# A change to a kernel

A Trainium2 kernel in Tile. Each change is traced through the code before it is run; then its result is given, and at the end why.

## The inputs

From the reference program:

~~~python
D_MODEL = 1024
BATCH = 1
SEQ = 4096
DEPTH = 1
N_META = 16
LRU_WIDTH = 1024
LRU_HEADS = 8
LRU_BLOCK = LRU_WIDTH // LRU_HEADS
CONV_WIDTH = 4
LRU_C = 8.0
RET_HEADS = 8
RET_QK_DIM = 64
RET_V_DIM = 128
RET_QK_WIDTH = RET_HEADS * RET_QK_DIM
RET_WIDTH = RET_HEADS * RET_V_DIM
CHUNK = 128
ROPE_BASE = 10000.0
MIX_WIDTH = LRU_WIDTH + RET_WIDTH
SPLIT_SIZES = (LRU_WIDTH, LRU_WIDTH, RET_QK_WIDTH, RET_QK_WIDTH, RET_WIDTH, RET_WIDTH)
IN_WIDTH = sum(SPLIT_SIZES)
EPS = 1e-6
kernel_name = 'hymba_style_rglru_retention_hybrid'
_first_inputs = setup_inputs
_narrow_inputs = setup_inputs
~~~

The reference program's inputs, by name, type and shape:

~~~text
x: float32 [1, 4096, 1024]
meta_tokens: float32 [16, 1024]
norm_gain: float32 [1, 1024]
w_in: float32 [1, 1024, 5120]
conv_w: float32 [1, 4, 1024]
conv_b: float32 [1, 1024]
w_rg: float32 [1, 8, 128, 128]
b_rg: float32 [1, 1024]
w_ig: float32 [1, 8, 128, 128]
b_ig: float32 [1, 1024]
lru_lambda: float32 [1, 1024]
ret_norm_gain: float32 [1, 1024]
w_out: float32 [1, 2048, 1024]
final_norm_gain: float32 [1024]
~~~

## The kernel

This version passes the check below.

~~~python
import math
from contextlib import ExitStack
import numpy as np
import concourse.bass as bass
import concourse.tile as tile
from concourse import mybir
from concourse._compat import with_exitstack
F32 = mybir.dt.float32
F32R = mybir.dt.float32r
AF = mybir.ActivationFunctionType
ALU = mybir.AluOpType
PSUM = bass.MemoryType.PSUM
DRAM = bass.MemoryType.DRAM
P = 128
D = 1024
KT = D // P
SEQ = 4096
NM = 16
NT = SEQ // P
HEADS = 8
QK = 64
VD = 128
EPS = 1e-6
LW = 1024
TB = 512
NBIG = 28
@with_exitstack
def hybrid_kernel(ctx: ExitStack, tc: tile.TileContext, xa, x, meta, w_in, w_out,
                  w_rg, w_ig, vecs, fgain, trig, trigm, mask, dec, ident, out):
    nc = tc.nc
    store = nc.sync
    cpool = ctx.enter_context(tc.tile_pool(name="const", bufs=1))
    big = ctx.enter_context(tc.tile_pool(name="big", bufs=NBIG))
    raws = ctx.enter_context(tc.tile_pool(name="raws", bufs=6))
    dpool = ctx.enter_context(tc.tile_pool(name="dpool", bufs=1, space=DRAM))
    psp = ctx.enter_context(tc.tile_pool(name="psp", bufs=2, space=PSUM))
    acd = ctx.enter_context(ExitStack())
    mp = acd.enter_context(tc.tile_pool(name="mp", bufs=2))
    ydram = [dpool.tile([P, 16, P], F32, name=f"ydram{n}") for n in range(NT)]
    def const(shape, name, src=None, dtype=F32):
        t = cpool.tile(shape, dtype, name=name)
        if src is not None:
            nc.sync.dma_start(out=t, in_=src)
        return t
    vec = const([P, 10, 8], "vec", vecs)
    gain = vec[:, 0, :]
    pm_half = const([P, 8], "pm_half")
    nc.vector.memset(pm_half, -0.5)
    rstd = const([P, NT + 1], "rstd")
    ssum = const([P, NT + 1], "ssum")
    state = const([P, 2, VD], "state")
    es = const([P, NT, 2], "es")
    er = const([P, NT], "er")
    carry = const([P, 4], "carry")
    hist = const([P, 4, 3], "hist")
    hb = const([P, 2, 8], "hb")
    wsc = const([P, 16], "wsc")
    c4 = const([P, 8], "c4")
    cm2 = const([P, 8], "cm2")
    def rsqrt_mean(dst, src, np_, cols, scale):
        nc.gpsimd.tensor_scalar(dst, src, scale, EPS, op0=ALU.mult, op1=ALU.add)
        nc.gpsimd.tensor_tensor(dst, dst, pm_half[:np_, :cols], op=ALU.pow)
    def channel_constants():
        nc.vector.tensor_scalar(hb, vec[:, 2:4, :], 0.5, None, op0=ALU.mult)
        nc.vector.memset(wsc[:, 0:8], 0.5)
        nc.vector.tensor_scalar(wsc[:, 8:16], vec[:, 5, :], 0.5, None, op0=ALU.mult)
        lam = vec[:, 4, :]
        tmp = {}
        for nm in ("ee", "nabs", "z", "zp", "w", "w2", "acc", "ml", "sp"):
            tmp[nm] = const([P, 8], "lam_" + nm)
        ee, nabs, z, zp, w, w2, acc, ml, sp = tmp.values()
        nc.vector.memset(ee, math.e)
        nc.scalar.activation(nabs, lam, AF.Abs)
        nc.vector.tensor_scalar(nabs, nabs, -1.0, None, op0=ALU.mult)
        nc.gpsimd.tensor_tensor(z, ee, nabs, op=ALU.pow)
        nc.vector.tensor_scalar(zp, z, 2.0, None, op0=ALU.add)
        nc.vector.reciprocal(zp, zp)
        nc.vector.tensor_tensor(w, z, zp, op=ALU.mult)
        nc.vector.tensor_tensor(w2, w, w, op=ALU.mult)
        nc.vector.memset(acc, 1.0 / 19.0)
        for n in range(17, 0, -2):
            nc.vector.tensor_tensor(acc, acc, w2, op=ALU.mult)
            nc.vector.tensor_scalar(acc, acc, 1.0 / n, None, op0=ALU.add)
        nc.vector.tensor_tensor(acc, acc, w, op=ALU.mult)
        nc.vector.tensor_scalar(ml, lam, -1.0, 0.0, op0=ALU.mult, op1=ALU.max)
        nc.vector.scalar_tensor_tensor(sp, acc, 2.0, ml, op0=ALU.mult, op1=ALU.add)
        nc.vector.tensor_scalar(c4, sp, 2.0, None, op0=ALU.mult)
        nc.vector.tensor_scalar(cm2, sp, -4.0, None, op0=ALU.mult)
    def split(src, hi, lo, scale=None):
        if scale is None:
            nc.scalar.activation(hi, src, AF.Identity)
            return nc.vector.tensor_tensor(lo, src, hi.bitcast(F32), op=ALU.subtract)
        else:
            nc.scalar.activation(hi, src, AF.Identity, scale=scale)
            nc.vector.scalar_tensor_tensor(lo, src, scale, hi.bitcast(F32),
                                           op0=ALU.mult, op1=ALU.subtract)
    def mm3(ps, a, b, start, stop):
        (ah, al), (bh, bl) = a, b
        nc.tensor.matmul(ps, ah, bh, start=start, stop=False)
        nc.tensor.matmul(ps, ah, bl, start=False, stop=False)
        nc.tensor.matmul(ps, al, bh, start=False, stop=stop)
    w_lru = w_in.rearrange("(k p) c -> p k c", p=P)
    idf = None
    def lru_weight(ph, b, kind, fast):
        c0 = kind * LW + (4 * ph + b) * P
        raw = raws.tile([P, KT, P], F32, tag="raw", name="lraw")
        lloads.append(nc.sync.dma_start(out=raw, in_=w_lru[:, :, c0:c0 + P]))
        hi = big.tile([P, KT, P], F32R, tag="b", name="lwh")
        lo = big.tile([P, KT, P], F32R, tag="b", name="lwl")
        if fast:
            for k in range(KT):
                split(raw[:, k], hi[:, k], lo[:, k], scale=gain[:, k:k + 1])
        else:
            nc.gpsimd.tensor_tensor(raw, raw, gain.unsqueeze(2).to_broadcast([P, KT, P]), op=ALU.mult)
            split(raw, hi, lo)
        return hi, lo
    def gate_weight(ph):
        raw = raws.tile([P, 2, 4, P], F32, tag="raw", name="graw")
        nc.sync.dma_start(out=raw[:, 0], in_=w_rg[4 * ph:4 * ph + 4].rearrange("h i j -> i h j"))
        nc.sync.dma_start(out=raw[:, 1], in_=w_ig[4 * ph:4 * ph + 4].rearrange("h i j -> i h j"))
        hi = big.tile([P, 2, 4, P], F32R, tag="b", name="gwh")
        lo = big.tile([P, 2, 4, P], F32R, tag="b", name="gwl")
        split(raw, hi, lo)
        return hi, lo
    rws, rxs = {}, {}
    xloads = []
    lloads = []
    def ret_w(ph, kind, k2):
        if (ph, kind, k2) not in rws:
            raw = raws.tile([P, 2, 512], F32, tag="raw", name="cwraw")
            if kind == 0:
                for s in range(2):
                    c0 = 2048 + 512 * s + 256 * ph
                    nc.sync.dma_start(out=raw[:, :, s * 256:(s + 1) * 256],
                                      in_=w_lru[:, 2 * k2:2 * k2 + 2, c0:c0 + 256])
            else:
                c0 = 2048 + 1024 * kind + 512 * ph
                nc.sync.dma_start(out=raw, in_=w_lru[:, 2 * k2:2 * k2 + 2, c0:c0 + 512])
            hi = big.tile([P, 2, 512], F32R, tag="b", name="cwh")
            lo = big.tile([P, 2, 512], F32R, tag="b", name="cwl")
            for k in range(2):
                split(raw[:, k], hi[:, k], lo[:, k], scale=gain[:, 2 * k2 + k:2 * k2 + k + 1])
            rws[ph, kind, k2] = (hi, lo)
        return rws[ph, kind, k2]
    def ret_x(ph, n):
        if (ph, n) not in rxs:
            if n < 0:
                raw = raws.tile([P, KT, NM], F32, tag="raw", name="mraw")
                nc.sync.dma_start(out=raw, in_=xa[:, :, 0:NM])
                xm = big.tile([P, KT, P], F32R, tag="b", name="xm")
                nc.gpsimd.memset(xm.bitcast(F32), 0.0)
                split(raw, xm[:, :, 0:NM], xm[:, :, 32:32 + NM])
                rxs[ph, n] = xm
            else:
                i = next(j for j, tt in enumerate(ttiles) if n in tt[2])
                o = (n - ttiles[i][2][0]) * P + (NM if i == 0 else 0)
                parts = []
                for s, nm in enumerate(("xhi", "xlo")):
                    t = big.tile([P, KT, P], F32R, tag="b", name=nm)
                    nc.sync.dma_start(out=t.bitcast(F32), in_=xsd[i][s][:, :, o:o + P])
                    parts.append(t)
                rxs[ph, n] = tuple(parts)
        return rxs[ph, n]
    wst = [[[dpool.tile([P, 2, 512], F32, name=f"wst{h}_{i}_{g}") for g in range(2)] for i in range(8)]
           for h in range(2)]
    hdram = [dpool.tile([P, D], F32, name=f"hdram{n}") for n in range(NT)]
    def stage_w(h, k):
        r = []
        for kk in (k, k + 4):
            t = raws.tile([P, 2, 512], F32, tag="raw", name="sraw")
            r0 = (8 * h + kk) * P
            nc.sync.dma_start(out=t, in_=w_out[r0:r0 + P, :].rearrange("p (c d) -> p c d", c=2))
            nc.scalar.activation(t, t, AF.Identity, scale=wsc[:, 8 * h + kk:8 * h + kk + 1])
            r.append(t)
        (b11, b12), (b21, b22) = [(t[:, 0], t[:, 1]) for t in r]
        def put(i, src):
            store.dma_start(out=wst[h][i][k // 2][:, k % 2, :], in_=src)
        put(1, b11)
        put(2, b21)
        put(3, b22)
        nc.vector.tensor_tensor(b11, b12, b11, op=ALU.subtract)
        put(5, b11)
        nc.vector.tensor_tensor(b12, b22, b12, op=ALU.subtract)
        put(7, b12)
        nc.vector.tensor_tensor(b22, b22, b11, op=ALU.subtract)
        put(6, b22)
        nc.vector.tensor_tensor(b21, b21, b22, op=ALU.subtract)
        put(4, b21)
    wo = {}
    xwp = osp = gb = None
    chain = []
    def load(out_, in_):
        with ExitStack() as st:
            if chain:
                st.enter_context(tc.issue_after(chain.pop().ins))
            chain.append(nc.sync.dma_start(out=out_, in_=in_))
    ORDER = ((1, 0), (6, 1), (7, 2), (5, 3), (2, 0), (4, 2), (3, 3))
    def out_w(h, i, g):
        if (h, i, g) not in wo:
            raw = raws.tile([P, 2, 512], F32, tag="raw", name="oraw")
            load(raw, wst[h][i][g])
            pool = xwp if i in (3, 4) or (i, g) == (2, 1) else big
            hi = pool.tile([P, 2, 512], F32R, tag="b", name="owh")
            lo = pool.tile([P, 2, 512], F32R, tag="b", name="owl")
            split(raw, hi, lo)
            wo[h, i, g] = (hi, lo)
        return wo[h, i, g]
    class Unit:
        def __init__(self, h, n0, n1):
            self.h, self.n, self.y, self.raw = h, (n0, n1), {}, None
        def load(self):
            self.raw = []
            for n in self.n:
                t = raws.tile([P, 2, 4, P], F32, tag="raw", name="yraw")
                load(t, ydram[n][:, 8 * self.h:8 * self.h + 8, :].rearrange("p (g k) t -> p g k t", g=2))
                self.raw.append(t)
        def operand(self, i):
            if self.raw is None:
                self.load()
            (a11, a12), (a21, a22) = [(t[:, 0], t[:, 1]) for t in self.raw]
            if i == 6:
                if osp is None:
                    self.s1 = mp.tile([P, 4, P], F32, tag="mm", name="s1", bufs=4)
                else:
                    self.s1 = osp.tile([P, 4, P], F32, name="s1")
                nc.vector.tensor_tensor(self.s1, a21, a22, op=ALU.add)
                nc.vector.tensor_tensor(a21, a11, a21, op=ALU.subtract)
                nc.vector.tensor_tensor(a11, self.s1, a11, op=ALU.subtract)
            elif i == 3:
                nc.vector.tensor_tensor(a12, a12, a11, op=ALU.subtract)
            src = {1: a11, 6: a11, 7: a21, 5: getattr(self, "s1", None), 2: a12, 4: a22, 3: a12}[i]
            t = big.tile([P, 2, 4, P], F32R, tag="b", name="yop")
            self.y[i] = t
            return split(src, t[:, 0], t[:, 1])
    def residual(u):
        u.r = []
        for n in u.n:
            t = raws.tile([P, D], F32, tag="raw", name="xres")
            load(t, hdram[n])
            u.r.append(t)
    def late_unit(u):
        return u.h == 1 and u.n[1] == NT - 1
    def product(u, i, b):
        if i == 1:
            u.g = [psp.tile([P, 512], F32, tag=t, name=f"o{t}") for t in "abcd"]
        if i == 7:
            u.x = [osp.tile([P, D], F32, name=f"h{j}") for j in range(2)]
            if late_unit(u):
                residual(u)
        yt, ps = u.y[i], u.g[b]
        more = i in (2, 3, 4)
        for k in range(4):
            hi, lo = out_w(u.h, i, k // 2)
            ah, al = yt[:, 0, k, :], yt[:, 1, k, :]
            bh, bl = hi[:, k % 2], lo[:, k % 2]
            nc.tensor.matmul(ps, ah, bh, start=k == 0 and not more, stop=False, skip_group_check=more)
            nc.tensor.matmul(ps, ah, bl, start=False, stop=False, skip_group_check=more)
            mm = nc.tensor.matmul(ps, al, bh, start=False, stop=k == 3, skip_group_check=more)
        return mm
    def combine(u, i):
        g = u.g
        if i == 1:
            u.u = osp.tile([P, 512], F32, name="u2")
            nc.scalar.copy(out=u.u, in_=g[0])
            return
        if i == 6:
            return nc.vector.tensor_tensor(u.u, u.u, g[1], op=ALU.add)
        x0, x1 = u.x
        if i == 7:
            return nc.vector.tensor_tensor(x1[:, 512:], u.u, g[2], op=ALU.add)
        add = lambda o, p, q: nc.vector.tensor_tensor(o, p, q, op=ALU.add)
        if i == 5:
            return add(x1[:, 512:], x1[:, 512:], g[3])
        if late_unit(u):
            r0, r1 = u.r
            if i == 2:
                add(r0[:, 512:], r0[:, 512:], u.u)
                add(r1[:, :512], r1[:, :512], u.u)
                add(x1[:, 512:], r1[:, 512:], x1[:, 512:])
                return add(x0[:, :512], r0[:, :512], g[0])
            if i == 4:
                op = add(x1[:, :512], r1[:, :512], g[2])
                finished(u, 1, g[2])
            else:
                op = add(x0[:, 512:], r0[:, 512:], g[3])
                finished(u, 0, g[3])
            return op
        if i == 2:
            return nc.scalar.copy(out=x0[:, :512], in_=g[0])
        if i == 4:
            op = add(x1[:, :512], u.u, g[2])
            finished(u, 1, g[2])
        else:
            op = add(x0[:, 512:], u.u, g[3])
            finished(u, 0, g[3])
        return op
    ending = []
    def finished(u, j, sq):
        t, n = u.x[j], u.n[j]
        if u.h == 0:
            nc.gpsimd.dma_start(out=hdram[n], in_=t, accum_op=ALU.add)
            return
        if not late_unit(u):
            nc.gpsimd.dma_start(out=t, in_=hdram[n], accum_op=ALU.add)
        for c in range(2):
            nc.scalar.activation(sq, t[:, 512 * c:512 * c + 512], AF.Square, accum_out=es[:, n, c:c + 1])
        nc.gpsimd.tensor_scalar(er[:, n:n + 1], es[:, n, 0:1], es[:, n, 1:2], D * EPS,
                                op0=ALU.add, op1=ALU.add)
        nc.gpsimd.tensor_tensor(er[:, n:n + 1], er[:, n:n + 1], pm_half[:, 0:1], op=ALU.pow)
        ending.append((t, n))
    def end(keep=0):
        while len(ending) > keep:
            t, n = ending.pop(0)
            nc.vector.scalar_tensor_tensor(t, t, er[:, n:n + 1], gb, op0=ALU.mult, op1=ALU.mult)
            nc.gpsimd.dma_start(out=out[n * P:(n + 1) * P, :], in_=t)
    steps = []
    for h in range(2):
        for grp in [(0, 2)] + [(2 * v,) for v in range(2, 16)]:
            us = [Unit(h, n, n + 1) for n in grp]
            steps += [(u, i, b) for i, b in ORDER for u in us]
    def sweep():
        ready = 0
        for s, (u, i, b) in enumerate(steps):
            while ready < (8 if s < 4 else min(len(steps), max(10, s + 9))):
                v, j, _ = steps[ready]
                if j not in v.y:
                    sp = v.operand(j)
                ready += 1
            if s == 4:
                for j, _ in ORDER:
                    for g in range(2):
                        out_w(0, j, g)
            mm = product(u, i, b)
            if s == 3:
                yield mm, sp
                for v, j, _ in steps[:3]:
                    combine(v, j)
            if s >= 3:
                op = combine(u, i)
            if i == 4 or (i, u.n[0]) == (6, 4):
                with tc.issue_after(op.ins):
                    end(2 if i == 6 else 0)
            if u.h == 0 and u.n[1] == NT - 1:
                for g in range(2):
                    out_w(1, i, g)
        end()
    bounds = [0, NM + 2 * P] + [NM + 4 * P + TB * i for i in range(8)]
    ttiles = []
    for i in range(len(bounds) - 1):
        lo_, hi_ = bounds[i], bounds[i + 1]
        ttiles.append((lo_, hi_ - lo_, list(range(max(0, (lo_ - NM) // P), (hi_ - NM) // P))))
    xsd = [[dpool.tile([P, KT, tt[1]], F32, name=f"xs{i}_{s}") for s in range(2)]
           for i, tt in enumerate(ttiles)]
    rrow = [dpool.tile([1, TB], F32, name=f"rrow{i}") for i in range(len(ttiles))]
    with ExitStack() as ab:
        tp = ab.enter_context(tc.tile_pool(name="ab_t", bufs=1))
        def stats_tile(n):
            xn = raws.tile([P, D], F32, tag="raw", name="xn")
            if n < 0:
                nc.sync.dma_start(out=xn[:NM], in_=meta)
                nc.scalar.activation(xn[:NM], xn[:NM], AF.Square, accum_out=ssum[:NM, NT:NT + 1])
                rsqrt_mean(rstd[:NM, NT:NT + 1], ssum[:NM, NT:NT + 1], NM, 1, 1.0 / D)
                nc.gpsimd.tensor_copy(out=rstd[32:32 + NM, NT:NT + 1], in_=rstd[:NM, NT:NT + 1])
            else:
                nc.sync.dma_start(out=xn, in_=x[n * P:(n + 1) * P, :])
                nc.scalar.activation(xn, xn, AF.Square, accum_out=ssum[:, n:n + 1])
                rsqrt_mean(rstd[:, n:n + 1], ssum[:, n:n + 1], P, 1, 1.0 / D)
        def stats(i):
            t0, T, tiles = ttiles[i]
            if i == 0:
                stats_tile(-1)
            for n in tiles:
                stats_tile(n)
            if i > 0:
                store.dma_start(out=rrow[i][0, :T].rearrange("(n p) -> p n", p=P),
                                in_=rstd[:, tiles[0]:tiles[-1] + 1])
        def load_rb(ph, i):
            t0, T, tiles = ttiles[i]
            rb = mp.tile([P, TB], F32, tag="rb", name="rb", bufs=2)
            if ph == 0 and i == 0:
                pr = psp.tile([P, TB], F32, tag="c", name="pr")
                nc.tensor.matmul(pr[:, 0:NM], rstd[:NM, NT:NT + 1].to_broadcast([NM, P]), idf[:NM, :NM],
                                 start=True, stop=True)
                for j, n in enumerate(tiles):
                    nc.tensor.matmul(pr[:, NM + j * P:NM + (j + 1) * P],
                                     rstd[:, n:n + 1].to_broadcast([P, P]), idf, start=True, stop=True)
                nc.vector.tensor_copy(out=rb[:, :T], in_=pr[:, :T])
                store.dma_start(out=rrow[i][:, :T], in_=rb[0:1, :T])
            else:
                nc.sync.dma_start(out=rb[:, :T],
                                  in_=rrow[i][:, :T].partition_broadcast(P).rearrange("a b c -> a (b c)"))
            return rb
        def load_x(ph, i, k2):
            t0, T, tiles = ttiles[i]
            kk = slice(2 * k2, 2 * k2 + 2)
            if ph == 1 and i > 1:
                parts = []
                for s, nm in enumerate(("xhi", "xlo")):
                    t = big.tile([P, 2, TB], F32R, tag="b", name=nm)
                    nc.sync.dma_start(out=t[:, :, :T].bitcast(F32), in_=xsd[i][s][:, kk, :])
                    parts.append(t)
                return parts
            raw = raws.tile([P, 2, TB], F32, tag="raw", name="xraw")
            xloads.append(nc.sync.dma_start(out=raw[:, :, :T], in_=xa[:, 2 * k2:2 * k2 + 2, t0:t0 + T]))
            hi = big.tile([P, 2, TB], F32R, tag="b", name="xhi")
            lo = big.tile([P, 2, TB], F32R, tag="b", name="xlo")
            if ph == 0 and i == 0 and k2 >= 2:
                nc.scalar.activation(hi[:, :, :T], raw[:, :, :T], AF.Identity)
                nc.gpsimd.tensor_tensor(lo[:, :, :T], raw[:, :, :T], hi[:, :, :T].bitcast(F32), op=ALU.subtract)
            else:
                split(raw[:, :, :T], hi[:, :, :T], lo[:, :, :T])
            return hi, lo
        def keep_x(i, parts):
            with tc.issue_after(lloads[-1].ins):
                for k2, pair in enumerate(parts):
                    for s, t in enumerate(pair):
                        store.dma_start(out=xsd[i][s][:, 2 * k2:2 * k2 + 2, :], in_=t[:, :, :ttiles[i][1]].bitcast(F32))
        def proj(ps, wt, parts, T):
            whi, wlo = wt
            for k in range(KT):
                hi, lo = parts[k // 2]
                mm3(ps[:, :T], (whi[:, k, :], wlo[:, k, :]), (hi[:, k % 2, :T], lo[:, k % 2, :T]),
                    k == 0, k == KT - 1)
        def block_front(ph, i, b, px, rb, T):
            ch = 4 * ph + b
            xl = mp.tile([P, 3 + TB], F32, tag="xlb", name="xlb", bufs=2)
            if i == 0:
                nc.vector.memset(xl[:, 0:3], 0.0)
            else:
                nc.vector.tensor_copy(out=xl[:, 0:3], in_=hist[:, b, :])
            nc.vector.tensor_tensor(xl[:, 3:3 + T], px[:, :T], rb[:, :T], op=ALU.mult)
            nc.vector.tensor_copy(out=hist[:, b, :], in_=xl[:, T:T + 3])
            xc = mp.tile([P, TB], F32, tag="xc", name="xc", bufs=2)
            head = nc.scalar.activation(xc[:, :T], xl[:, 3:3 + T], AF.Identity,
                                 bias=vec[:, 1, ch:ch + 1], scale=vec[:, 9, ch:ch + 1])
            for j in range(3):
                conv = nc.vector.scalar_tensor_tensor(xc[:, :T], xl[:, j:j + T], vec[:, 6 + j, ch:ch + 1],
                                               xc[:, :T], op0=ALU.mult, op1=ALU.add)
            xch = mp.tile([P, TB], F32R, tag="xch", name="xch", bufs=2)
            xcl = mp.tile([P, TB], F32R, tag="xcl", name="xcl", bufs=2)
            split(xc[:, :T], xch[:, :T], xcl[:, :T])
            return xc, xch, xcl, conv, head
        def block_back(ph, gw, st, T):
            b, xc, xch, xcl, pg, rb = st
            ch = 4 * ph + b
            ps = []
            for g in range(2):
                pgt = psp.tile([P, TB], F32, tag="cd"[g], name="pgt")
                mm3(pgt[:, :T], (gw[0][:, g, b, :], gw[1][:, g, b, :]), (xch[:, :T], xcl[:, :T]), True, True)
                ps.append(pgt)
            sg = tp.tile([P, TB], F32, tag="sg", name="sg", bufs=5)
            tg = mp.tile([P, TB], F32, tag="tg", name="tg", bufs=1)
            nc.vector.tensor_tensor(sg[:, :T], pg[:, :T], rb[:, :T], op=ALU.mult)
            nc.scalar.activation(tg[:, :T], sg[:, :T], AF.Tanh, scale=0.5)
            nc.vector.scalar_tensor_tensor(sg[:, :T], tg[:, :T], 1.0, sg[:, :T], op0=ALU.add, op1=ALU.mult)
            a = tp.tile([P, TB], F32, tag="a", name="a", bufs=4)
            t = tp.tile([P, TB], F32, tag="t", name="t", bufs=4)
            m = tp.tile([P, TB], F32, tag="m", name="m", bufs=4)
            nc.scalar.activation(a[:, :T], ps[0][:, :T], AF.Tanh, bias=hb[:, 0, ch:ch + 1], scale=0.5)
            nc.scalar.activation(m[:, :T], ps[1][:, :T], AF.Tanh, bias=hb[:, 1, ch:ch + 1], scale=0.5)
            nc.scalar.activation(t[:, :T], a[:, :T], AF.Tanh, bias=c4[:, ch:ch + 1], scale=c4[:, ch:ch + 1])
            ex = nc.scalar.activation(a[:, :T], a[:, :T], AF.Exp, bias=cm2[:, ch:ch + 1], scale=cm2[:, ch:ch + 1])
            nc.vector.scalar_tensor_tensor(m[:, :T], m[:, :T], 1.0, xc[:, :T], op0=ALU.add, op1=ALU.mult)
            return b, a, t, m, sg, ex
        def tail_roots(backs, T):
            with tc.issue_after(backs[-1][-1].ins):
                for b, a, t, m, sg, ex in backs:
                    nc.scalar.activation(t[:, :T], t[:, :T], AF.Sqrt, scale=0.25)
        def tail(ph, i, back, T, tiles):
            b, a, t, m, sg, ex = back
            ch = 4 * ph + b
            nc.vector.scalar_tensor_tensor(t[:, :T], a[:, :T], 1.0, t[:, :T], op0=ALU.add, op1=ALU.mult)
            nc.vector.tensor_tensor(m[:, :T], m[:, :T], t[:, :T], op=ALU.mult)
            nc.vector.tensor_tensor_scan(t[:, :T], a[:, :T], m[:, :T],
                                         0.0 if i == 0 else carry[:, b:b + 1],
                                         op0=ALU.mult, op1=ALU.add)
            nc.vector.tensor_copy(out=carry[:, b:b + 1], in_=t[:, T - 1:T])
            nc.vector.tensor_tensor(sg[:, :T], sg[:, :T], t[:, :T], op=ALU.mult)
            o = NM if i == 0 else 0
            for j, n in enumerate(tiles):
                store.dma_start(out=ydram[n][:, ch, :], in_=sg[:, o + j * P:o + (j + 1) * P])
        lw, gws, xparts = {}, {}, {}
        def get_w(ph, b, kind, fast=False):
            if (ph, b, kind) not in lw:
                lw[ph, b, kind] = lru_weight(ph, b, kind, fast)
            return lw[ph, b, kind]
        def get_x(ph, i, k2):
            if (ph, i, k2) not in xparts:
                xparts[ph, i, k2] = load_x(ph, i, k2)
            return xparts[ph, i, k2]
        def get_g(ph):
            if ph not in gws:
                gws[ph] = gate_weight(ph)
            return gws[ph]
        last = len(ttiles) - 1
        prev = None
        backs, tails = [], []
        def finish(prev, conv=None):
            nonlocal backs, tails
            ph, gw, st, Tp, pi_, ptiles = prev
            backs.append(block_back(ph, gw, st, Tp))
            if len(backs) == 4:
                tail_roots(backs, Tp)
                tails = [(ph, pi_, bk, Tp, ptiles) for bk in backs]
                backs = []
            if tails and conv is not None:
                with tc.issue_after(conv.ins):
                    tail(*tails.pop(0))
        for ph in range(2):
            for i, (t0, T, tiles) in enumerate(ttiles):
                if ph == 0 and i == 0:
                    wz = big.tile([P, KT, P], F32R, tag="b", name="wz")
                    nc.vector.memset(wz[:, 0:4, :].bitcast(F32), 0.0)
                    pz = psp.tile([P, TB], F32, tag="c", name="pz")
                    for _ in range(12):
                        nc.tensor.matmul(pz, wz[:, 0, :], wz[:, 0:4, :], start=True, stop=True)
                    get_x(0, 0, 0)
                    get_w(0, 0, 0, True)
                parts = [get_x(ph, i, k2) for k2 in range(4)]
                if ph == 0 and i == 0:
                    get_w(0, 0, 1, True)
                    idf = const([P, P], "idf", ident)
                    get_w(0, 1, 0)
                    get_w(0, 1, 1)
                    stats(0)
                rb = None
                for b in range(4):
                    px = psp.tile([P, TB], F32, tag="a", name="px")
                    proj(px, get_w(ph, b, 0), parts, T)
                    pg = psp.tile([P, TB], F32, tag="b", name="pg")
                    proj(pg, get_w(ph, b, 1), parts, T)
                    if rb is None:
                        rb = load_rb(ph, i)
                        gw = get_g(ph)
                        if ph == 0 and i == 0:
                            channel_constants()
                    xc, xch, xcl, conv, head = block_front(ph, i, b, px, rb, T)
                    if prev is not None:
                        finish(prev, conv)
                    if b == (1 if i else 2) and ph == 0 and i < last:
                        with tc.issue_after(head.ins):
                            stats(i + 1)
                    if i == last:
                        if ph == 0:
                            if b == 0:
                                get_w(1, 0, 0)
                                get_w(1, 0, 1)
                            elif b == 1:
                                for k2 in range(3):
                                    get_x(1, 0, k2)
                            elif b == 2:
                                get_x(1, 0, 3)
                                get_g(1)
                        else:
                            if b == 0:
                                for k2 in range(3):
                                    ret_w(0, 0, k2)
                            elif b == 1:
                                ret_w(0, 0, 3)
                                ret_x(0, -1)
                            elif b == 2:
                                ret_x(0, 0)
                                ret_w(0, 1, 0)
                    prev = (ph, gw, (b, xc, xch, xcl, pg, rb), T, i, tiles)
                if (ph == 0) == (i > 1):
                    keep_x(i, parts)
            if ph == 0:
                get_w(1, 1, 0)
                get_w(1, 1, 1)
            else:
                for k2 in range(1, 4):
                    ret_w(0, 1, k2)
        finish(prev)
        while tails:
            tail(*tails.pop(0))
    with ExitStack() as cd:
        tp = cd.enter_context(tc.tile_pool(name="cd_t", bufs=2, reuse_waits="tile"))
        kp = cd.enter_context(tc.tile_pool(name="cd_c", bufs=2, reuse_waits="tile"))
        pads = []
        for nm in ("qbh", "qbl", "sbh", "sbl"):
            t = kp.tile([P, 2, 2, P], F32R, name=nm, bufs=1)
            nc.gpsimd.memset(t.bitcast(F32), 0.0)
            pads.append(t)
        qbh, qbl, sbh, sbl = pads
        def transpose4(dst, src):
            sv = src.rearrange("p (a g e) -> p a g e", a=4, g=4)
            for g in range(4):
                for q in range(4):
                    ins = nc.vector.transpose(dst[32 * g:32 * g + 32, :, 32 * q:32 * q + 32],
                                              sv[32 * q:32 * q + 32, :, g, :])
            return ins
        def state_parts():
            for j in range(2):
                r = slice(64 * j, 64 * j + 64)
                nc.scalar.copy(out=sbh[r, :, j, :], in_=state[r])
                nc.vector.tensor_tensor(sbl[r, :, j, :], state[r], sbh[r, :, j, :].bitcast(F32), op=ALU.subtract)
        late = []
        for ph in range(2):
            wts = {}
            def weights(kind):
                return [ret_w(ph, kind, k2) for k2 in range(4)]
            def proj(kind, xs):
                wt = weights(kind)
                ps = psp.tile([P, 512], F32, tag="abb"[kind], name=f"ps{kind}")
                xh, xl = xs
                for k in range(KT):
                    hi, lo = wt[k // 2]
                    mm3(ps, (xh[:, k, :], xl[:, k, :]), (hi[:, k % 2], lo[:, k % 2]), k == 0, k == KT - 1)
                return ps
            def proj_meta(kind, xm, c0):
                wt = weights(kind)
                ps = psp.tile([P, 512], F32, tag="ab"[kind], name=f"psm{kind}")
                for k in range(KT):
                    for s in range(2):
                        nc.tensor.matmul(ps[:, c0:], xm[:, k, :], wt[k // 2][s][:, k % 2, c0:],
                                         start=(k == 0 and s == 0), stop=(k == KT - 1 and s == 1))
                rm, rm32 = rstd[:NM, NT:NT + 1], rstd[32:32 + NM, NT:NT + 1]
                t = mp.tile([NM, 512], F32, tag="mm", name="mt", bufs=4)
                nc.scalar.activation(t[:, c0:], ps[32:32 + NM, c0:], AF.Identity, scale=rm32)
                r = mp.tile([NM, 512], F32, tag="mm", name="mr", bufs=4)
                nc.vector.scalar_tensor_tensor(r[:, c0:], ps[:NM, c0:], rm, t[:, c0:], op0=ALU.mult, op1=ALU.add)
                return r
            def rope(src, tg, rows, h0, h1, col, dcols):
                nh = h1 - h0
                pv = src[:rows, h0 * QK:h1 * QK].rearrange("p (h d) -> p h d", d=QK)
                m1 = mp.tile([P, 8, QK], F32, tag="tg", name="m1", bufs=1)
                m2 = mp.tile([P, 8, QK], F32, tag="xc", name="m2")
                rd = mp.tile([P, 8, QK], F32, tag="rb", name="rd")
                if col is None:
                    sc = dcols
                else:
                    sc = mp.tile([P, 8], F32, tag="sc", name="sc")
                    nc.gpsimd.tensor_scalar(sc, dcols, rstd[:, col:col + 1], None, op0=ALU.mult)
                nc.vector.tensor_tensor(m1[:rows, h0:h1], pv, tg[:rows, 0:64].unsqueeze(1).to_broadcast([rows, nh, QK]),
                                        op=ALU.mult)
                for s in range(2):
                    nc.vector.tensor_tensor(
                        m2[:rows, h0:h1, 32 * s:32 * s + 32], pv[:, :, 32 - 32 * s:64 - 32 * s],
                        tg[:rows, 64 + 32 * s:96 + 32 * s].unsqueeze(1).to_broadcast([rows, nh, 32]), op=ALU.mult)
                nc.vector.tensor_tensor(m1[:rows, h0:h1], m1[:rows, h0:h1], m2[:rows, h0:h1], op=ALU.add)
                nc.vector.tensor_tensor(rd[:rows, h0:h1], m1[:rows, h0:h1],
                                        sc.unsqueeze(2).to_broadcast([rows, nh, QK]), op=ALU.mult)
                return rd
            def front_qk(n):
                cur = {"n": n, "xs": ret_x(ph, n)}
                tg = mp.tile([P, 128], F32, tag="trig", name="tg")
                with tc.issue_after(xloads[-1].ins):
                    tl = nc.sync.dma_start(out=tg, in_=trig[n])
                with tc.issue_after(tl.ins):
                    if ph == 0:
                        store.dma_start(out=hdram[n], in_=x[n * P:(n + 1) * P, :])
                    elif n % 3 == 2 and n < 24:
                        stage_w(n // 12, n // 3 % 4)
                pqk = proj(0, cur["xs"])
                rd = rope(pqk, tg, P, 0, 8, n, dc[:, 0, :])
                kn = tp.tile([P, 2, 256], F32R, tag="kn", name="kn")
                split(rd[:, 4:8].rearrange("p h d -> p (h d)"), kn[:, 0], kn[:, 1])
                cur["rd"], cur["kn"] = rd, kn
                return cur
            def front_v(cur):
                n = cur["n"]
                pv_ = proj(1, cur["xs"])
                v = mp.tile([P, 512], F32, tag="xc", name="v")
                nc.scalar.activation(v, pv_, AF.Identity, scale=rstd[:, n:n + 1])
                cur["v"] = v
                if n < NT - 1:
                    vh = mp.tile([P, 512], F32R, tag="xch", name="vh")
                    vl = mp.tile([P, 512], F32R, tag="xcl", name="vl")
                    split(v, vh, vl)
                    cur["vs"] = (vh, vl)
            def front_g(cur):
                n = cur["n"]
                pg = proj(2, cur["xs"])
                gs = tp.tile([P, 512], F32, tag="gs", name="gs")
                th = tp.tile([P, 512], F32, tag="th", name="th", bufs=1)
                hr = tp.tile([P, 1], F32, tag="hr", name="hr")
                nc.gpsimd.tensor_scalar(hr, rstd[:, n:n + 1], 0.5, None, op0=ALU.mult)
                nc.scalar.activation(th, pg, AF.Tanh, scale=hr)
                nc.scalar.activation(gs, pg, AF.Identity, scale=rstd[:, n:n + 1])
                nc.vector.scalar_tensor_tensor(gs, th, 1.0, gs, op0=ALU.add, op1=ALU.mult)
                cur["gs"] = gs
                pT = tp.tile([P, 4, P], F32, tag="pT", name="pT", bufs=1)
                cur["tr"] = transpose4(pT, cur["rd"].rearrange("p h d -> p (h d)"))
                qh = tp.tile([P, 4, P], F32R, tag="qh", name="qh")
                ql = tp.tile([P, 4, P], F32R, tag="ql", name="ql")
                split(pT, qh, ql)
                for j in range(2):
                    r = slice(64 * j, 64 * j + 64)
                    nc.scalar.copy(out=qbh[r, :, j, :], in_=pT[r, 0:2, :])
                    nc.scalar.copy(out=qbl[r, :, j, :], in_=ql[r, 0:2, :].bitcast(F32))
                cur["q"] = (qh, ql)
            def back_s(st):
                qh, ql = st["q"]
                pS = psp.tile([P, 4, P], F32, tag="c", name="pS")
                for p2 in range(2):
                    mm3(pS[:, 2 * p2:2 * p2 + 2, :], (qh[:, 2 + p2, :], ql[:, 2 + p2, :]),
                        (qbh[:, p2], qbl[:, p2]), True, True)
                sm = tp.tile([P, 4, P], F32, tag="sm", name="sm")
                nc.vector.tensor_tensor(sm, pS, msk.rearrange("p (h c) -> p h c", c=P), op=ALU.mult)
                st["sm"] = sm
            def back_o(st):
                n, sm, v, kn = st["n"], st["sm"], st["v"], st["kn"]
                qh, ql = st["q"]
                po = psp.tile([P, 4, VD], F32, tag="d", name="po")
                for p2 in range(2):
                    mm3(po[:, 2 * p2:2 * p2 + 2, :], (qh[:, p2, :], ql[:, p2, :]), (sbh[:, p2], sbl[:, p2]),
                        True, False)
                    for j in range(2):
                        h = 2 * p2 + j
                        nc.tensor.matmul(po[:, h, :], sm[:, h, :], v[:, h * VD:(h + 1) * VD],
                                         start=False, stop=(j == 1))
                if n < NT - 1:
                    vh, vl = st["vs"]
                    pkv = psp.tile([P, 2, 2, VD], F32, tag="d", name="pkv")
                    for p2 in range(2):
                        c = slice(p2 * 128, p2 * 128 + 128)
                        c2 = slice(p2 * 256, p2 * 256 + 256)
                        mm3(pkv[:, p2], (kn[:, 0, c], kn[:, 1, c]), (vh[:, c2], vl[:, c2]), True, True)
                    for p2 in range(2):
                        for j in range(2):
                            r = slice(64 * j, 64 * j + 64)
                            nc.vector.scalar_tensor_tensor(state[r, p2, :], state[r, p2, :], dc[r, 2, p2:p2 + 1],
                                                           pkv[r, p2, j, :], op0=ALU.mult, op1=ALU.add)
                    state_parts()
                mv = tp.tile([P, 4, 2], F32, tag="mv", name="mv")
                bs = tp.tile([P, 4, 6], F32, tag="bs", name="bs")
                for h in range(4):
                    nc.vector.bn_stats(bs[:, h, :], po[:, h, :])
                    nc.vector.bn_aggr(mv[:, h, :], bs[:, h, :])
                rs = tp.tile([P, 4], F32, tag="rs", name="rs")
                rsqrt_mean(rs, mv[:, :, 1], P, 4, 1.0)
                nb = tp.tile([P, 4], F32, tag="nb", name="nb")
                nc.gpsimd.tensor_tensor(nb, mv[:, :, 0], rs, op=ALU.mult)
                nc.gpsimd.tensor_scalar(nb, nb, -1.0, None, op0=ALU.mult)
                on = mp.tile([P, 4, VD], F32, tag="xlb", name="on")
                for h in range(4):
                    nc.scalar.activation(on[:, h, :], po[:, h, :], AF.Identity, bias=nb[:, h:h + 1],
                                         scale=rs[:, h:h + 1])
                st["on"] = on
            def back_g(st):
                on = st["on"]
                nc.vector.tensor_tensor(on, on, st["gs"].rearrange("p (h d) -> p h d", d=VD), op=ALU.mult)
            def back_y(st, ph=ph):
                n, on = st["n"], st["on"]
                yt = mp.tile([P, 4, P], F32, tag="mm", name="yt", bufs=4)
                py = psp.tile([P, 4, P], F32, tag="c", name="py")
                for h in range(4):
                    nc.tensor.transpose(py[:, h, :], on[:, h, :], idf)
                nc.scalar.copy(out=yt, in_=py)
                store.dma_start(out=ydram[n][:, 8 + 4 * ph:12 + 4 * ph, :], in_=yt)
            msk = kp.tile([P, 4 * P], F32, tag="msk", name="msk", bufs=1)
            dc = mp.tile([P, 3, 8], F32, tag="dc", name="dc")
            tgm = mp.tile([P, 128], F32, tag="trig", name="tgm")
            weights(0)
            xm = ret_x(ph, -1)
            with tc.issue_after(xloads[-1].ins):
                nc.sync.dma_start(out=tgm[:NM], in_=trigm)
                nc.sync.dma_start(out=dc, in_=dec[ph])
                nc.sync.dma_start(out=msk, in_=mask[ph])
            mk = proj_meta(0, xm, 256)
            cur = front_qk(0)
            rdm = rope(mk, tgm, NM, 4, 8, None, dc[:NM, 1, 4:8])
            mv_ = proj_meta(1, xm, 0)
            vm = mv_
            front_v(cur)
            pkv = psp.tile([P, 2, 2, VD], F32, tag="d", name="pkvm")
            for h in range(4):
                p2, j = divmod(h, 2)
                nc.tensor.matmul(pkv[64 * j:64 * j + 64, p2, j, :], rdm[:NM, 4 + h, :], vm[:, h * VD:(h + 1) * VD],
                                 start=True, stop=True)
            for j in range(2):
                r = slice(64 * j, 64 * j + 64)
                nc.scalar.copy(out=state[r], in_=pkv[r, :, j, :])
            state_parts()
            front_g(cur)
            with tc.issue_after(cur["tr"].ins):
                for st, bg, by in late:
                    bg(st)
                    by(st)
            prev, prev2 = cur, None
            for n in range(1, NT + 1):
                cur = front_qk(n) if n < NT else None
                if n == NT - 1:
                    if ph == 0:
                        for k2 in range(4):
                            ret_w(1, 0, k2)
                    else:
                        for g in range(2):
                            out_w(0, 1, g)
                back_s(prev)
                if cur is not None:
                    front_v(cur)
                if n == NT - 1:
                    if ph == 0:
                        ret_x(1, -1)
                        for k2 in range(4):
                            ret_w(1, 1, k2)
                    else:
                        for g in range(2):
                            out_w(0, 6, g)
                if cur is not None:
                    front_g(cur)
                if n == NT - 1:
                    if ph == 0:
                        ret_x(1, 0)
                    else:
                        for g in range(2):
                            out_w(0, 7, g)
                back_o(prev)
                if ph == 0 and n == NT:
                    late = [(prev2, back_g, back_y), (prev, back_g, back_y)]
                elif prev2 is not None:
                    with tc.issue_after((cur or prev)["tr"].ins):
                        back_g(prev2)
                        back_y(prev2)
                prev, prev2 = cur, prev
            if ph == 1:
                sw = sweep()
                mark, sp = next(sw)
                with tc.issue_after(sp.ins):
                    back_g(prev2)
                with tc.issue_after(mark.ins):
                    back_y(prev2)
    acd.close()
    with ExitStack() as ee_:
        xwp = ee_.enter_context(tc.tile_pool(name="e_w", bufs=10, reuse_waits="tile"))
        osp = ee_.enter_context(tc.tile_pool(name="e_s", bufs=2, reuse_waits="tile"))
        gb = osp.tile([P, D], F32, name="gb", bufs=1)
        nc.sync.dma_start(out=gb, in_=fgain.partition_broadcast(P).rearrange("a b c -> a (b c)"))
        nc.vector.tensor_scalar(gb, gb, math.sqrt(D), None, op0=ALU.mult)
        for _ in sw:
            pass
def _tables():
    f = np.float32
    half = QK // 2
    inv = (10000.0 ** (-np.arange(half, dtype=np.float64) / half)).astype(f)
    ang = (np.arange(NM + SEQ, dtype=f)[:, None] * inv[None, :]).astype(f).astype(np.float64)
    cos, sin = np.cos(ang), np.sin(ang)
    tab = np.concatenate([cos, cos, -sin, sin], axis=1).astype(f)
    trigm = tab[:NM]
    trig = tab[NM:].reshape(NT, P, 128)
    lg = np.log1p(-np.exp2(-5.0 - np.arange(HEADS, dtype=np.float64)))
    idx = np.arange(P, dtype=np.float64)
    mask = np.zeros((2, P, 4, P))
    dec = np.zeros((2, P, 3, 8))
    for h in range(HEADS):
        ph, j = divmod(h, 4)
        ok = idx[None, :] >= idx[:, None]
        mask[ph, :, j, :] = np.where(ok, np.exp(-P * lg[h]), 0.0)
        dec[ph, :, 0, j] = np.exp((idx + 1.0) * lg[h])
        dec[ph, :, 0, 4 + j] = np.exp((P - 1.0 - idx) * lg[h]) * QK ** -0.5
        dec[ph, :NM, 1, 4 + j] = np.exp((NM - 1.0 - idx[:NM]) * lg[h]) * QK ** -0.5
    for ph in range(2):
        for p2 in range(2):
            for j in range(2):
                dec[ph, 64 * j:64 * j + 64, 2, p2] = np.exp(P * lg[4 * ph + 2 * p2 + j])
    return trig, trigm, mask.reshape(2, P, 4 * P).astype(f), dec.astype(f)
def kernel(**inputs):
    import concourse.bacc as _bacc
    from concourse.bass_utils import run_bass_kernel_spmd as _run
    i = {k: np.asarray(v) for k, v in inputs.items()}
    x = i["x"][0]
    col = lambda v: v.reshape(8, P).T
    trig, trigm, mask, dec = _tables()
    vecs = np.stack([col(i["norm_gain"][0]), col(i["conv_b"][0]), col(i["b_rg"][0]), col(i["b_ig"][0]),
                     col(i["lru_lambda"][0]), col(i["ret_norm_gain"][0])]
                    + [col(i["conv_w"][0, j]) for j in range(4)], axis=1)
    arrays = {
        "xa": np.concatenate([i["meta_tokens"], x]).reshape(NM + SEQ, KT, P).transpose(2, 1, 0),
        "x": x,
        "meta": i["meta_tokens"],
        "w_in": i["w_in"][0],
        "w_out": i["w_out"][0],
        "w_rg": i["w_rg"][0],
        "w_ig": i["w_ig"][0],
        "vecs": vecs,
        "fgain": i["final_norm_gain"].reshape(1, D),
        "trig": trig,
        "trigm": trigm,
        "mask": mask,
        "dec": dec,
        "ident": np.eye(P, dtype=np.float32),
    }
    nc = _bacc.Bacc("TRN2", target_bir_lowering=False, num_devices=1)
    feed, args = {}, []
    for name, a in arrays.items():
        a = np.ascontiguousarray(a)
        feed[f"in_{name}_dram"] = a
        args.append(nc.dram_tensor(f"in_{name}_dram", a.shape, mybir.dt.from_np(a.dtype),
                                   kind="ExternalInput").ap())
    args.append(nc.dram_tensor("out_0_dram", (SEQ, D), F32, kind="ExternalOutput").ap())
    with tile.TileContext(nc, schedule_with_timeline_sim=True) as tc:
        hybrid_kernel(tc, *args)
    r = _run(nc, [feed], core_ids=[0])
    return r.results[0]["out_0_dram"].reshape(1, SEQ, D)
~~~

## The check

Each version is built for the chip and then run in the instruction-level simulator with its race detector on. The run must end, and the outputs must be finite and agree with the reference within bounds. A version can fail by a data race, a semaphore race, a deadlock, NaN or inf, wrong values, a read of memory that it has not written, or a refusal by the build. The simulator fills memory that was never written with NaN and refuses most reads of bytes that still belong to an earlier tile. Tile gives a tile its slot at its first write; tiles of one tag take their slots in the order in which the code first writes them, while other ready work may be reordered; a deadlock over slots is found when the kernel is built.

## Change 1, to the kernel above

~~~diff
--- before.py
+++ after.py
@@ -86,9 +86,10 @@
         nc.vector.scalar_tensor_tensor(sp, acc, 2.0, ml, op0=ALU.mult, op1=ALU.add)
         nc.vector.tensor_scalar(c4, sp, 2.0, None, op0=ALU.mult)
         nc.vector.tensor_scalar(cm2, sp, -4.0, None, op0=ALU.mult)
+    hi_op = [None]
     def split(src, hi, lo, scale=None):
         if scale is None:
-            nc.scalar.activation(hi, src, AF.Identity)
+            hi_op[0] = nc.scalar.activation(hi, src, AF.Identity)
             return nc.vector.tensor_tensor(lo, src, hi.bitcast(F32), op=ALU.subtract)
         else:
             nc.scalar.activation(hi, src, AF.Identity, scale=scale)
@@ -277,7 +278,10 @@
                 add(r0[:, 512:], r0[:, 512:], u.u)
                 add(r1[:, :512], r1[:, :512], u.u)
                 add(x1[:, 512:], r1[:, 512:], x1[:, 512:])
-                return add(x0[:, :512], r0[:, :512], g[0])
+                op = add(x0[:, :512], r0[:, :512], g[0])
+                square(u, 1, 1, g[0])
+                square(u, 0, 0, g[0])
+                return op
             if i == 4:
                 op = add(x1[:, :512], r1[:, :512], g[2])
                 finished(u, 1, g[2])
@@ -300,19 +304,37 @@
         if u.h == 0:
             nc.gpsimd.dma_start(out=hdram[n], in_=t, accum_op=ALU.add)
             return
-        if not late_unit(u):
+        if late_unit(u):
+            square(u, j, 1 - j, sq)
+            root(t, n)
+        else:
             nc.gpsimd.dma_start(out=t, in_=hdram[n], accum_op=ALU.add)
-        for c in range(2):
-            nc.scalar.activation(sq, t[:, 512 * c:512 * c + 512], AF.Square, accum_out=es[:, n, c:c + 1])
+            adding.append((u, j, sq))
+    adding = []
+    def square(u, j, c, sq):
+        n = u.n[j]
+        nc.scalar.activation(sq, u.x[j][:, 512 * c:512 * c + 512], AF.Square, accum_out=es[:, n, c:c + 1])
+    def root(t, n):
         nc.gpsimd.tensor_scalar(er[:, n:n + 1], es[:, n, 0:1], es[:, n, 1:2], D * EPS,
                                 op0=ALU.add, op1=ALU.add)
         nc.gpsimd.tensor_tensor(er[:, n:n + 1], er[:, n:n + 1], pm_half[:, 0:1], op=ALU.pow)
         ending.append((t, n))
+    def added(mark, keep=0):
+        while len(adding) > keep:
+            u, j, sq = adding.pop(0)
+            with tc.issue_after(mark.ins):
+                for c in range(2):
+                    square(u, j, c, sq)
+            root(u.x[j], u.n[j])
     def end(keep=0):
         while len(ending) > keep:
             t, n = ending.pop(0)
-            nc.vector.scalar_tensor_tensor(t, t, er[:, n:n + 1], gb, op0=ALU.mult, op1=ALU.mult)
-            nc.gpsimd.dma_start(out=out[n * P:(n + 1) * P, :], in_=t)
+            parts = 2 if n >= NT - 2 else 1
+            for c in range(parts):
+                cols = slice(c * D // parts, (c + 1) * D // parts)
+                nc.vector.scalar_tensor_tensor(t[:, cols], t[:, cols], er[:, n:n + 1], gb[:, cols],
+                                               op0=ALU.mult, op1=ALU.mult)
+                (nc.gpsimd if parts == 1 else nc.sync).dma_start(out=out[n * P:(n + 1) * P, cols], in_=t[:, cols])
     steps = []
     for h in range(2):
         for grp in [(0, 2)] + [(2 * v,) for v in range(2, 16)]:
@@ -337,6 +359,8 @@
                     combine(v, j)
             if s >= 3:
                 op = combine(u, i)
+            if i == 7 or (i, u.n[0]) == (1, 4):
+                added(hi_op[0], 2 if i == 1 else 0)
             if i == 4 or (i, u.n[0]) == (6, 4):
                 with tc.issue_after(op.ins):
                     end(2 if i == 6 else 0)
~~~

### Trace

1. Hunks in order.
 (a) `hi_op = [None]`, and `split` without a scale now records its ScalarE activation in `hi_op[0]`.
 (b) Late unit, `i == 2`: after the last add, `square(u, 1, 1, g[0])` and `square(u, 0, 0, g[0])` use bank `g[0]` as scratch and write `es`.
 (c) `finished`: a late unit squares one half and calls `root`. Any other h=1 unit issues its accumulating DMA and appends `(u, j, sq)` to the new list `adding`. `added(mark, keep)` later does the squares and `root`, and `root` appends to `ending`.
 (d) `end`: the last two row blocks go out as two column halves, on `nc.sync`.
 (e) `sweep`: `added(hi_op[0], 2 if i == 1 else 0)` runs when `i == 7` or at `(1, 4)`, before the `end` call.
 Touched: `es`, `er`, PSUM tags a, c and d, and the lifetimes of `osp` tiles `h0` and `h1`.

2. Names. Are `square`, `root`, `adding` and `hi_op` bound before use? All are defined in the enclosing function before the `sweep` generator is first advanced. `hi_op[0]` is set by every unscaled split, the first `lru_weight` or gate splits among them, so `mark.ins` exists. This closes at `hi_op[0] = nc.scalar.activation(hi, src, AF.Identity)`.

3. Late unit (h=1, n=30,31). Are the halves final when squared? At `i == 2`, `x1[:, 512:]` has just received r1 through `add(x1[:, 512:], r1[:, 512:], x1[:, 512:])`, after its own i=7 and i=5 terms. `x0[:, :512]` is the add returned as `op`. `finished(u, 1, ...)` then squares column 1-1=0 of x1 after the add into `x1[:, :512]`, and `finished(u, 0, ...)` squares column 1-0=1 of x0. Each `es[:, n, c]` is written once before `root`. The scratch `g[0]` was last read by the `x0[:, :512]` add; the ScalarE write into that bank is a tracked dependency on the same tile. ScalarE writing fp32 to PSUM is legal by the Trainium skill's PSUM page. Sound.

4. `end` in halves. For n=30, `parts` is 2, and `cols` is 0:512 then 512:1024. VectorE reads SBUF operands starting at partition 0, and HWDGE stores plain fp32 without a cast or accumulate. All 1024 columns are covered.

5. Now the lists, by hand. h=1 begins with the pair group (0, 2); call its units A (n=0,1) and B (n=2,3). `for i, b in ORDER for u in us` gives A1 B1 A6 B6 A7 B7 A5 B5 A2 B2 A4 B4 A3 B3. Unit C (n=4,5) follows alone: C1 C6 C7 C5 C2 C4 C3.
 In h=0 `finished` returns early, so both lists are empty on entry to h=1.
 A7, B7: `added` finds nothing.
 A4: `finished(A, 1)` gives `adding=[A1x]` (A1x meaning A's x1). `end(0)` finds `ending` empty.
 B4: `adding=[A.x1, B.x1]`, `ending` empty.
 A3, B3: `adding=[A.x1, B.x1, A.x0, B.x0]`.

6. C1: `(i, u.n[0]) == (1, 4)`, so `added(hi_op[0], 2)` runs. The length is 4, so two are popped: A.x1 and B.x1. Their `root` calls make `ending=[A.x1, B.x1]`.
 C6: `(6, 4)` calls `end(2)`. The loop is `while len(ending) > keep`, and 2 > 2 is false. Nothing is scaled or stored.
 C7: `combine` writes `x1[:, 512:]` of C. Afterwards `added(..., 0)` pops the two x0 entries, and `ending` has four.
 C5, C2: no `end`.
 C4: `op = add(x1[:, :512], u.u, g[2])`, then `with tc.issue_after(op.ins): end(0)` scales and stores all four.

7. Which slots does C's x1 need? `u.x = [osp.tile([P, D], F32, name=f"h{j}") for j in range(2)]` in a pool with `bufs=2`. Does each name carry its own slots? `const` allocates many tiles through one variable `t` in a `bufs=1` pool under distinct names, all live together, so the name makes the tag. Tag `h1` therefore has two slots. A.x1 and B.x1 were first written at A7 and B7 and hold both. C.x1 is the third, first written at C7.

8. When is A.x1 or B.x1 released? A release depends on all accessors of the tile. The last ones are `nc.vector.scalar_tensor_tensor(t[:, cols], ...)` and the output DMA, both emitted by `end(0)` at C4. The scaling is on VectorE and `op` is a VectorE add, so `issue_after(op.ins)` binds the scaling behind `op`.
 `op` writes C.x1, and so needs C7's first write, which needs an `h1` slot.
 The chain: C.x1's slot waits for A.x1's or B.x1's release; the release waits for its scaling; the scaling waits for `op` of C4; `op` waits for C.x1. It is a closed cycle.

9. Could reordering break it? Ready work may move, but the scaling is not ready: it has an explicit edge to `op`. B.x1 is in the same list behind the same edge, so the second slot does not help.
 Was the cycle there before? Formerly A4 called `finished(A, 1)`, which put A.x1 in `ending` directly, and `end(0)` in the same step stored it, behind A's own add. Likewise B.x1 at B4. Only the x0 tiles stayed for C4, and that `op` touches x1, `u.u` and `g[2]`, not C.x0, so no cycle formed. The deferral through `adding` creates it.

10. Does a later unit repeat it? Unit D (n=6) needs one `h1` slot and C holds one; B.x1 would have been stored at C4, so a steady trip would run. The failure is confined to C, which every run must pass.

11. Remaining: PSUM scratch. The x1 squares at C1 write A's and B's tag `c` banks before C7's product claims a `c` slot. The x0 squares at C7 write tag `d` banks before C5's product claims one. Each is bound behind an operand split at most eight steps ahead. Tag `b` has 28 slots, 18 holding h=1 weights (16 for products 1, 6, 7, 5 and 2 for `(2, 0)`), leaving 10 for operands; the split eight ahead reuses a slot from two steps back. No cycle there.

12. Weighing. The late unit, the halves and the PSUM scratch hold. The slot cycle at unit n=4 of h=1 is certain on every schedule: two `h1` slots, both held by tiles whose last use is ordered behind a write to the third. The forecast is a deadlock over slots, reported while the kernel is built, before any value is computed.

Verdict before the run: it deadlocks (chance of passing: 5 in 100).

### Result

The version deadlocked.

~~~text
DeadlockException: Deadlock detected!
Tile h1_23534 (needed by I-23547, InstTensorTensor from kernel.py::271) is waiting for a slot of tag 'h1' (without tag= or offset=, a tile's tag is its name) of pool 'e_s' (bufs=2); all of that tag's slots are held by h1_23303, h1_23322.
Tile h0_23533 (needed by I-23587, InstTensorCopy from kernel.py::293) is waiting for a slot of tag 'h0' (without tag= or offset=, a tile's tag is its name) of pool 'e_s' (bufs=2); all of that tag's slots are held by h0_23302, h0_23321.
Tile oa_23784 (needed by I-23788, InstMatmult from kernel.py::257) is waiting for a slot of tag 'a' of pool 'psp' (bufs=2); all of that tag's slots are held by oa_23488, oa_23642.
Tile oc_23786 (needed by I-23823, InstMatmult from kernel.py::257) is waiting for a slot of tag 'c' of pool 'psp' (bufs=2); all of that tag's slots are held by oc_23490, oc_23644.
Tile od_23787 (needed by I-23847, InstMatmult from kernel.py::257) is waiting for a slot of tag 'd' of pool 'psp' (bufs=2); all of that tag's slots are held by od_23491, od_23645.
Tile yop_23760 (needed by I-23761, InstActivation from kernel.py::92) is waiting for a slot of tag 'b' of pool 'big' (bufs=28); all of that tag's slots are held by owh_23034, owh_23040, owh_23066, owh_23072, owh_23100, owh_23106, owh_23128, owh_23134, owh_23156, owl_23035, owl_23041, owl_23067, owl_23073, owl_23101, owl_23107, owl_23129, owl_23135, owl_23157, yop_23425, yop_23443, yop_23572, yop_23589, yop_23618, yop_23660, yop_23676, yop_23702, yop_23718, yop_23735.
Tile yraw_24182 (needed by I-24183, InstDMACopy from kernel.py::197) is waiting for a slot of tag 'raw' of pool 'raws' (bufs=6); all of that tag's slots are held by yraw_23756, yraw_23758, yraw_23898, yraw_23900, yraw_24040, yraw_24042.
Tile s1_24061 (needed by I-24062, InstTensorTensor from kernel.py::227) is waiting for a slot of tag 's1' (without tag= or offset=, a tile's tag is its name) of pool 'e_s' (bufs=2); all of that tag's slots are held by s1_23777, s1_23919.
[cut]
~~~

## Trying a fix

Steps 6 to 8 found it: `h1_23303` and `h1_23322` are A.x1 and B.x1, `h1_23534` is C.x1 at line 271. The repair must queue both scalings before C7; C6's `op` touches only `u.u` and `g[1]`, so `end` there should keep nothing.

~~~diff
--- before.py
+++ after.py
@@ -364,5 +364,5 @@
             if i == 4 or (i, u.n[0]) == (6, 4):
                 with tc.issue_after(op.ins):
-                    end(2 if i == 6 else 0)
+                    end()
             if u.h == 0 and u.n[1] == NT - 1:
                 for g in range(2):
~~~

At C6 `ending` holds exactly A.x1 and B.x1; both are scaled and stored before C7 needs an `h1` slot. The x0 pair still leaves at C4, whose `op` does not touch C.x0, so `h0` clears. Later units add one holder per tag. The remaining risk is a second cycle through marks and PSUM scratch: the mark at C7 splits D5's operand, which needs only C1's product, so none is expected. The late unit's stores have not run. Chance of passing: 85 in 100.

The patched version passed the check.

The run confirms that `end()` at C6 opens the cycle; the patched version was not run on a chip. It cures the fault and gives up only the holding back of the x1 scalings until C4; the deferral of the squares stays. "The repair must queue both scalings" is false: C7 needs one slot, so `end(1)` at C6, which scales A.x1 alone, is another way to mend it, untested. "Needs only C1's product" is false too: D5's operand also reads D's `s1`.

## Why change 1 failed

The deciding rule comes from the code and the message: a slot is freed only after its holder's last use, and that use must not be ordered behind a write to a newer tile that needs the slot. Before the change, `end(0)` at A4 and B4 emitted each x1's store at once, so only x0 tiles waited for C4, whose `op` touches no x0 tile.

On a chip. The build stops while the instructions are being ordered, so no program exists and nothing reaches a chip.

The trace in hindsight. Steps 6 to 8 decided it. The message confirms step 7's "the name makes the tag" and step 11's count of 18 weight tiles and 10 operands. One slip, without effect, stands in step 2: "the first `lru_weight` or gate splits among them". The first `lru_weight` call is `get_w(0, 0, 0, True)`, which takes the scaled branch and records nothing; `get_x(0, 0, 0)` before it does. Step 11's finding that the square marks make no cycle is borne out, as are steps 3 and 4 on the late unit and the halves as far as the check goes: the patched version keeps those lines and passed. Step 12 named no second fault, and none showed.

To carry over. When a change defers a tile's last use through a list, count the list at each draining call with its `keep`, and check that the instruction it is ordered behind neither writes, nor waits for a write to, a newer tile of the same tag whose slots the waiting tiles fill.
